# A change to a kernel

A Trainium2 kernel in Tile. Each change is traced through the code before it is run; then its result is given, and at the end why.

## The inputs

From the reference program:

~~~python
D_MODEL = 1024
BATCH = 1
SEQ = 256
DEPTH = 2
HEAD_DIM = 64
SB_HEADS = 8
MOBA_HEADS = 8
SB_WIDTH = SB_HEADS * HEAD_DIM
MOBA_WIDTH = MOBA_HEADS * HEAD_DIM
SB_Q_BLOCK = 128
MOBA_BLOCK = 256
MOBA_TOPK = 3
MOBA_Q_CHUNK = 128
ROPE_THETA = 500000.0
ROPE_DIM = HEAD_DIM // 4
D_FF = -(-8 * D_MODEL // (3 * 256)) * 256
DEEPNORM_ALPHA = (2 * DEPTH) ** 0.25
DEEPNORM_BETA = (8 * DEPTH) ** -0.25
LN_EPS = 1e-5
IN_COLS = 3 * SB_WIDTH + 3 * MOBA_WIDTH + 2 * D_MODEL
kernel_name = "hybrid_stickbreaking_moba_swiglu_deepnorm"
_drawn_inputs = setup_inputs
def setup_inputs(seed: int = 0) -> dict:
    key = jax.random.key(seed)
    ks = jax.random.split(key, 12)
    nrm = lambda k, shape, s: jax.random.normal(k, shape, jnp.float32) * s
    L = DEPTH
    return {
        "x": jax.random.normal(ks[0], (BATCH, SEQ, D_MODEL), jnp.float32),
        "w_in": nrm(ks[1], (L, D_MODEL, IN_COLS), D_MODEL ** -0.5),
        "w_branch_sb": nrm(ks[2], (L, SB_WIDTH, D_MODEL), SB_WIDTH ** -0.5),
        "w_branch_moba": nrm(ks[3], (L, MOBA_WIDTH, D_MODEL), MOBA_WIDTH ** -0.5),
        "w_out": nrm(ks[4], (L, D_MODEL, D_MODEL), D_MODEL ** -0.5 * DEEPNORM_BETA),
        "ln_mix_g": 1.0 + nrm(ks[5], (L, D_MODEL), 0.02),
        "ln_mix_b": nrm(ks[6], (L, D_MODEL), 0.02),
        "w_ffn_gate": nrm(ks[7], (L, D_MODEL, D_FF), D_MODEL ** -0.5),
        "w_ffn_up": nrm(ks[8], (L, D_MODEL, D_FF), D_MODEL ** -0.5),
        "w_ffn_down": nrm(ks[9], (L, D_FF, D_MODEL), D_FF ** -0.5 * DEEPNORM_BETA),
        "ln_ffn_g": 1.0 + nrm(ks[10], (L, D_MODEL), 0.02),
        "ln_ffn_b": nrm(ks[11], (L, D_MODEL), 0.02),
    }
def setup_inputs(seed=0):
    import zlib
    import numpy as np
    out = dict(_drawn_inputs(seed))
    spreads = {}
    factors = {}
    for name, (base, spread) in spreads.items():
        noise = np.random.default_rng([zlib.crc32(name.encode()), seed]).standard_normal(out[name].shape)
        drawn = base * np.exp(spread * noise) if base else spread * noise
        out[name] = __import__('jax').numpy.asarray(drawn.astype(out[name].dtype))
    for name, factor in factors.items():
        out[name] = (out[name] * factor).astype(out[name].dtype)
    return out
~~~

## The kernel

This version passes the check below.

~~~python
from contextlib import ExitStack
import concourse.bass as bass
import concourse.tile as tile
from concourse import mybir
from concourse._compat import with_exitstack
F32 = mybir.dt.float32
F32R = mybir.dt.float32r
AF = mybir.ActivationFunctionType
OP = mybir.AluOpType
AX = mybir.AxisListType
PSUM = bass.MemoryType.PSUM
P = 128
DEPTH = 2
D = 1024
S = 256
KC = D // P
DH = 64
WIDTH = 512
NPAIR = 4
D_FF = 2816
NFC = D_FF // P
ROPE = 16
THETA = 500000.0
ALPHA = (2 * DEPTH) ** 0.25
EPS = 1e-5
NEG = -1e30
GCOLS = 1024
NG_LAYER = 122
EARLY = [*range(8), 8, 14, 9, 15, 20, 24, 21, 25, *range(10, 14), *range(16, 20), 22, 23, *range(26, 40)]
NACT = 12
NWIDE = 4
NTOK_FC = 4
class Weave:
    def __init__(self):
        self.t = self.act_t = self.dve_t = self.pool_t = 0.0
        self.sides = []
        self.busy = False
    def act(self, e, n, f, *args, **kw):
        f(*args, **kw)
        self.act_t = max(self.act_t, e) + n / 1200.0 + ACT_FIXED
        return self.act_t + HOP
    def dve(self, e, n, f, *args, **kw):
        f(*args, **kw)
        self.dve_t = max(self.dve_t, e) + n / 960.0 + DVE_FIXED
        return self.dve_t + HOP
    def pool(self, e, f, *args, **kw):
        f(*args, **kw)
        self.pool_t = max(self.pool_t, e) + 0.3
        return self.pool_t + HOP
    def add(self, gen, due=0.0, last=False):
        side = [gen, due]
        self.sides.insert(len(self.sides) if last or not self.sides else len(self.sides) - 1, side)
        return side
    def _step(self, side):
        self.busy = True
        try:
            side[1] = next(side[0])
        except StopIteration:
            self.sides.remove(side)
        self.busy = False
    def tick(self):
        if self.busy:
            return
        for side in list(self.sides):
            while side in self.sides and side[1] <= self.t:
                self._step(side)
    def start(self, gen):
        side = self.add(gen)
        if not self.busy:
            self._step(side)
        return side
    def finish(self, sides):
        left = [s for s in sides if s in self.sides]
        while left:
            side = min(left, key=lambda s: s[1])
            self._step(side)
            left = [s for s in left if s in self.sides]
class WeightStream:
    def __init__(self, nc, pool, w, total, weave, rings):
        self.nc, self.pool, self.w, self.total, self.weave = nc, pool, w, total, weave
        self.loaded, self.split = 0, NWHOLE
        self.done = -1
        self.current = 0
        self.rings = rings
        self._lay()
        self.dma_t = 1.7
        self.raw, self.parts, self.there, self.ready = {}, {}, {}, {}
    def _lay(self):
        self.place, self.after, there, c = [], [], [], 0
        for g in range(self.total):
            c += (shift(g % NG_LAYER) - c) % LINES
            if c + GCOLS > RING:
                c = shift(g % NG_LAYER)
            hit = [m for m, b in there if b < c + GCOLS and c < b + GCOLS]
            there = [(m, b) for m, b in there if m not in hit] + [(g, c)]
            self.place.append(c)
            self.after.append(max(hit, default=-1))
            c += GCOLS
    def _pieces(self, g):
        n = 2 if g < 4 else 1
        c = GCOLS // n
        return [slice(i * c, (i + 1) * c) for i in range(n)]
    def load(self, upto, between=lambda g, i: None):
        while self.loaded < min(upto, self.total):
            g = self.loaded
            t = self.pool.tile([P, GCOLS], F32, tag="raw", name=f"raw{g}", bufs=NRAW)
            for i, sl in enumerate(self._pieces(g)):
                self.nc.sync.dma_start(t[:, sl], self.w[place(g), :, sl])
                between(g, i)
            self.raw[g] = t
            self.dma_t = max(self.dma_t, self.ready.get(g - NRAW, 0.0) + 0.5) + 1.46
            self.there[g] = self.dma_t + 1.0
            self.loaded += 1
    def line(self):
        nc, weave = self.nc, self.weave
        while self.split < self.total:
            g = self.split
            ahead = g - self.current
            if self.after[g] > self.done:
                yield weave.t + 0.1
                continue
            if ahead >= LEAD and max(weave.dve_t, weave.act_t) > weave.t + BACKLOG:
                yield weave.t + 0.2
                continue
            self.load(g + NRAW)
            if ahead > 0:
                yield self.there[g]
            hi, lo = (ring[:, self.place[g]:self.place[g] + GCOLS] for ring in self.rings)
            t = self.raw.pop(g)
            n = GCOLS // len(self._pieces(g))
            for sl in self._pieces(g):
                e = weave.act(self.there[g], n, nc.scalar.copy, hi[:, sl], t[:, sl])
            if g - self.current > 0:
                yield e
            for sl in self._pieces(g):
                e = weave.dve(e, n, nc.vector.tensor_sub, lo[:, sl], t[:, sl], hi[:, sl].bitcast(F32))
            self.parts[g], self.ready[g] = (hi, lo), e
            self.split += 1
            self.load(g + 1 + NRAW)
    def used(self, g):
        self.done = max(self.done, g)
    def take(self, g):
        self.current = max(self.current, g)
        while self.split <= g:
            self.weave._step(self.side)
        self.weave.t = max(self.weave.t, self.ready[g])
        return self.parts[g]
LINES = 64
RING = 10 * GCOLS + LINES
NRAW = 6
NWHOLE = 2
X_AFTER = {(0, 1): ((1, 0), (0, 1)), (1, 1): ((1, 1), (0, 2)), (2, 1): ((1, 2),)}
NSPLIT = 10
HOLD = 8
N_WARM = 6
LEAD = 2
BACKLOG = 0.37
HOP = 0.21
ACT_FIXED = 0.08
DVE_FIXED = 0.06
MARGIN = 0.29
def place(g):
    l, r = divmod(g, NG_LAYER)
    return l * NG_LAYER + (EARLY[r] if r < len(EARLY) else r)
def shift(r):
    if 8 <= r < 16 or 24 <= r < 48 or 64 <= r < 100:
        return 16
    return 0
@with_exitstack
def hybrid_trunk_kernel(ctx: ExitStack, tc: tile.TileContext, w, xT_in, x_in, ln_in,
                        ident_in, mask_in, rope_in, out):
    nc = tc.nc
    big = ctx.enter_context(tc.tile_pool(name="big", bufs=1))
    wpool = ctx.enter_context(tc.tile_pool(name="wpool", bufs=1))
    acts = ctx.enter_context(tc.tile_pool(name="acts", bufs=NACT))
    const = ctx.enter_context(tc.tile_pool(name="const", bufs=1))
    work = ctx.enter_context(tc.tile_pool(name="work", bufs=1))
    small = ctx.enter_context(tc.tile_pool(name="small", bufs=2))
    psM = ctx.enter_context(tc.tile_pool(name="psM", bufs=2, space=PSUM))
    psC = ctx.enter_context(tc.tile_pool(name="psC", bufs=2, space=PSUM))
    psB = ctx.enter_context(tc.tile_pool(name="psB", bufs=2, space=PSUM))
    ctx.enter_context(tc.manual_schedule())
    def unit(name, shape, dt=F32):
        return acts.tile(shape, dt, tag="u4", name=name)
    def pair_tiles(name, shape):
        return tuple(unit(f"{name}_{n}", shape, F32R) for n in ("hi", "lo"))
    def small_work(name, shape):
        return work.tile(shape, F32, tag="T", name=name, bufs=3)
    def wide_work(name, dt=F32):
        return work.tile([P, 2, 384], dt, tag="A", name=name, bufs=NWIDE)
    def bankM(name, shape):
        return psM.tile(shape, F32, tag="M", name=name)
    def bankC(name, shape):
        return psC.tile(shape, F32, tag="C", name=name)
    taken = [False]
    def banksB(name):
        return psB.tile([P, 2, 512], F32, tag="B", name=name)
    def turnB():
        while taken[0]:
            yield weave.t + 0.1
        taken[0] = True
    few = big.tile([P, 32], F32, name="few")
    zero, mhalf = few[:, 0:1], few[:, 1:2]
    xT_hi = big.tile([P, KC, S], F32R, name="xT_hi")
    xT_lo = big.tile([P, KC, S], F32R, name="xT_lo")
    xs = [big.tile([P, D], F32, name=f"x{t}") for t in range(2)]
    whi = big.tile([P, RING], F32R, name="whi")
    rope = big.tile([P, 2, 2, ROPE], F32, name="rope")
    wlo = big.tile([P, RING], F32R, name="wlo")
    weave = Weave()
    ws = WeightStream(nc, wpool, w, DEPTH * NG_LAYER, weave, (whi, wlo))
    act, dve, pool = weave.act, weave.dve, weave.pool
    xT_raw = [unit(f"xT_raw{t}", [P, KC, P]) for t in range(2)]
    ident = const.tile([P, P], F32, name="ident")
    ends = const.tile([P, 384], F32, name="ends")
    mask = const.tile([P, 2, P], F32, name="mask")
    warm = small.tile([P, 1], F32, tag="nmu", name="warm")
    nc.gpsimd.memset(ends, 0.0)
    nc.gpsimd.memset(ends[:, P - 1::2 * P], 1.0)
    nc.vector.memset(zero, 0.0)
    nc.vector.memset(mhalf, -0.5)
    nc.scalar.activation(warm, zero, AF.Sigmoid)
    idle = unit("idle", [P, 512], F32R)
    nc.vector.memset(idle.bitcast(F32), 0.0)
    busy = bankC("busy", [P, 512])
    for i in range(N_WARM):
        nc.tensor.matmul(busy, idle[:, :P], idle, start=True, stop=True)
    def load_xT(t, ks):
        nc.sync.dma_start(xT_raw[t][:, ks, :], xT_in[:, t, ks, :])
    def split_xT(t, ks):
        n = (ks.stop - ks.start) * P
        hi = xT_hi[:, ks, t * P:(t + 1) * P]
        e = act(ws.dma_t, n, nc.scalar.copy, hi, xT_raw[t][:, ks, :])
        dve(e, n, nc.vector.tensor_sub, xT_lo[:, ks, t * P:(t + 1) * P], xT_raw[t][:, ks, :], hi.bitcast(F32))
    kcs = [slice(0, 2), slice(2, 4), slice(4, 8)]
    ws.side = weave.add(ws.line(), last=True)
    load_xT(0, kcs[0])
    def between(g, i):
        for t, k in X_AFTER.get((g, i), ()):
            load_xT(t, kcs[k])
    ws.load(4, between)
    for k in range(2):
        for t in range(2):
            split_xT(t, kcs[k])
    for k in range(4, KC, 2):
        split_xT(0, slice(k, k + 2))
        ws.take(k // 2)
        split_xT(1, slice(k, k + 2))
    weave.t = 4.5
    def late_loads():
        nc.sync.dma_start(ident, ident_in)
        nc.sync.dma_start(rope, rope_in)
        nc.sync.dma_start(mask, mask_in)
        yield 60.0
        for t in range(2):
            nc.sync.dma_start(xs[t], x_in[t * P:(t + 1) * P, :])
    weave.add(late_loads(), 12.0)
    def mm(o, a, b, start, stop):
        nc.tensor.matmul(o, a, b, start=start, stop=stop)
        n = 1
        for d in b.shape[1:]:
            n *= d
        weave.t += (max(n, 256) / 2400.0 + 0.002) * a.shape[0] / P
    def mm3(o, s_hi, s_lo, m_hi, m_lo, start, stop):
        mm(o, s_hi, m_hi, start, False)
        mm(o, s_hi, m_lo, False, False)
        mm(o, s_lo, m_hi, False, stop)
        weave.tick()
    def transpose(o, a):
        nc.tensor.transpose(o, a, ident)
        weave.t += 0.11
    def pe_after(e):
        weave.t = max(weave.t, e)
    def pe_done():
        return weave.t + HOP
    def split_line(hi, lo, src, n, e):
        e = act(e, n, nc.scalar.copy, hi, src)
        yield e
        return dve(e, n, nc.vector.tensor_sub, lo, src, hi.bitcast(F32))
    def split_to(hi, lo, src, n):
        return weave.start(split_line(hi, lo, src, n, pe_done()))
    def whole(o, g, t, first):
        raw = ws.raw[g].rearrange("p (k c) -> p k c", k=2)
        for k in range(2):
            nc.tensor.matmul(o, xT_raw[t][:, 2 * g + k, :], raw[:, k, :], start=first and k == 0, stop=False)
            weave.t += 4 * WIDTH / 2400.0
            weave.tick()
    def tok_major(o, g, t, first, last, k0):
        if g < NWHOLE:
            return whole(o, g, t, first)
        hi, lo = ws.take(g)
        hi = hi.rearrange("p (k c) -> p k c", k=2)
        lo = lo.rearrange("p (k c) -> p k c", k=2)
        for k in range(2):
            ts = slice(t * P, (t + 1) * P)
            mm3(o, xT_hi[:, k0 + k, ts], xT_lo[:, k0 + k, ts], hi[:, k, :], lo[:, k, :],
                first and k == 0, last and k == 1)
    def both_tokens(name, g0, put):
        acc = [banksB(f"{name}{t}")[:, 0, :] if g0 == 4 else bankM(f"{name}{t}", [P, WIDTH]) for t in range(2)]
        order = ((0, 0), (1, 0), (0, 1), (1, 1), (0, 2), (1, 2), (0, 3)) if g0 <= 4 else \
            ((0, 0), (0, 1), (0, 2), (1, 0), (1, 1), (0, 3), (1, 2))
        for t, k in order + ((1, 3),):
            tok_major(acc[t], g0 + k, t, k == 0, k == 3, 2 * k)
            if t == 1:
                ws.used(g0 + k)
            if k == 3:
                put(t, acc[t])
    def feat_major(o, g):
        hi, lo = ws.take(g)
        hi = hi.rearrange("p (k c) -> p k c", k=KC)
        lo = lo.rearrange("p (k c) -> p k c", k=KC)
        for k in range(KC):
            mm3(o, hi[:, k, :], lo[:, k, :], xT_hi[:, k, :], xT_lo[:, k, :], k == 0, k == KC - 1)
        ws.used(g)
    def token_out(o, g, t, s_hi, s_lo, first, last):
        hi, lo = ws.take(g)
        ts = slice(t * P, (t + 1) * P)
        for c0, ps in o:
            cs = slice(c0, c0 + ps.shape[-1])
            mm3(ps, s_hi[:, ts], s_lo[:, ts], hi[:, cs], lo[:, cs], first, last)
    ROWS = [slice(h * DH, (h + 1) * DH) for h in range(2)]
    def scaled_line(hi, lo, src, n, c, e):
        e = act(e, n, nc.scalar.activation, hi, src, AF.Copy, scale=c)
        yield e
        return dve(e, n, nc.vector.scalar_tensor_tensor, lo, src, c, hi.bitcast(F32), op0=OP.mult, op1=OP.subtract)
    def rope_line(name, ps, t, put):
        tmp = small_work(f"{name}_tok{t}", [P, 8, DH])
        e = act(pe_done(), WIDTH, nc.scalar.copy, tmp, ps.rearrange("p (h d) -> p h d", d=DH))
        yield e
        half = ROPE // 2
        a = small.tile([P, 8, ROPE], F32, tag="ra", name=f"{name}_ra{t}", bufs=1)
        b = small.tile([P, 8, ROPE], F32, tag="rb", name=f"{name}_rb{t}", bufs=1)
        cc = rope[:, t, 0, None, :].to_broadcast([P, 8, ROPE])
        s0 = rope[:, t, 1, None, :half].to_broadcast([P, 8, half])
        s1 = rope[:, t, 1, None, half:].to_broadcast([P, 8, half])
        mul = nc.vector.tensor_mul
        dve(e, P, mul, a, tmp[:, :, :ROPE], cc)
        dve(e, P // 2, mul, b[:, :, :half], tmp[:, :, half:ROPE], s0)
        dve(e, P // 2, mul, b[:, :, half:], tmp[:, :, :half], s1)
        e = dve(e, 2 * P, nc.vector.tensor_add, tmp[:, :, :ROPE], a, b)
        yield e + MARGIN
        tp = bankC(f"{name}_tp{t}", [P, NPAIR, P])
        flat = tmp.rearrange("p h d -> p (h d)")
        pe_after(e)
        for p in range(NPAIR):
            transpose(tp[:, p, :], flat[:, p * P:(p + 1) * P])
        yield pe_done()
        yield from put(tp, slice(t * P, (t + 1) * P), pe_done())
    PARTS = ((0, P), (P, 384))
    def scores(name, q, k, m, p0):
        ss = [banksB(f"{name}_s{j}") for j in range(2)]
        for j, s in enumerate(ss):
            for qs, ks in ((slice(0, P), slice(0, P)), (slice(P, S), slice(0, S))):
                for n, (a, b) in enumerate(((0, 0), (0, 1), (1, 0))):
                    for h, r in enumerate(ROWS):
                        mm(s[:, h, qs.start:qs.start + ks.stop], q[a][r, p0 + j, qs], k[b][r, p0 + j, ks],
                           n == 0, n == 2)
        e = pe_done()
        yield e
        ends_ = []
        for s in ss:
            diag = s.rearrange("p h (a c) -> p h a c", c=256)[:, :, :, :P]
            ends_.append(dve(e, 512, nc.vector.tensor_add, diag, diag,
                             mask[:, m, None, None, :].to_broadcast([P, 2, 2, P])))
        return ss, ends_
    def weighted(name, d, wts, v, oT, es, due=None):
        yield max(es) + MARGIN
        pTs = [banksB(f"{name}_pT{j}") for j in range(2)]
        pe_after(max(es))
        for pT, wt in zip(pTs, wts):
            for h in range(2):
                for c in range(3):
                    cs = slice(c * P, (c + 1) * P)
                    transpose(pT[:, h, cs], wt[:, h, cs])
        e = pe_done()
        yield e
        for j in range(2):
            parts = [wide_work(f"{name}_p{n}{j}", F32R) for n in ("hi", "lo")]
            e = yield from split_line(*parts, pTs[j][:, :, :384], 768, e)
            if j == 1:
                taken[0] = False
            weave.start(product_line(f"{name}_o{j}", 2 * d + j, parts, v, oT, e, due))
    def product_line(name, p, parts, v, oT, e, due):
        yield e + MARGIN
        while due is not None and len(due) < 2:
            yield weave.t + 0.1
        pe_after(e)
        o = bankC(name, [P, 2, S])
        for h in range(2):
            va, vb = (x[:, 2 * p + h].rearrange("p a c -> p (a c)") for x in v)
            for n, part in enumerate(parts):
                mm(o[:, h, :], va, part[:, h, :S], h == n == 0, False)
            for n, part in enumerate(parts):
                mm(o[:, h, P:], vb, part[:, h, S:], False, h == n == 1)
        e = pe_done()
        yield e
        if not oT:
            oT.extend(pair_tiles(name[:4] + "o", [P, NPAIR, S]))
        low = small_work(f"{name}_low", [P, 2, S])
        both = small_work(f"{name}_both", [P, S])
        e = act(e, 2 * S, nc.scalar.copy, low[:DH], o[DH:])
        yield e
        for h, r in enumerate(ROWS):
            e = dve(e, S, nc.vector.tensor_add, both[r], o[:DH, h, :], low[:DH, h, :])
        yield e
        yield from split_line(oT[0][:, p, :], oT[1][:, p, :], both, S, e)
    def sb_line(name, d, q, q_there, ps, v, oT, done):
        k = work.tile([P, 2, 2, S], F32R, tag="sbk", name=f"{name}k")
        k = [k[:, n] for n in range(2)]
        e = yield from split_line(*k, ps, WIDTH, pe_done())
        e = max(e, q_there[0])
        yield e + MARGIN
        yield from turnB()
        pe_after(e)
        ss, es = yield from scores(name, q, k, 0, 0)
        ws_, fs = [], []
        for s, e in zip(ss, es):
            yield e
            keep, beta = (wide_work(f"{name}_{n}{len(ws_)}") for n in ("keep", "beta"))
            e1 = act(e, 768, nc.scalar.activation, keep, s[:, :, :384], AF.Sigmoid, scale=-1.0)
            e2 = act(e, 768, nc.scalar.activation, beta, s[:, :, :384], AF.Sigmoid)
            e1 = weave.pool(e1, nc.gpsimd.memset, keep[:, :, P - 1::2 * P], 0.0)
            ws_.append((keep, beta))
            fs.append((e1, e2))
        done.append(name)
        es = []
        for (keep, beta), (e1, e2) in zip(ws_, fs):
            yield e1
            for h in range(2):
                back = keep[:, h, ::-1]
                dve(e1, 2 * 384, nc.vector.tensor_tensor_scan, back, back, ends[:, ::-1], 1.0, OP.mult, OP.add)
            w, nxt = (x.rearrange("p h c -> p (h c)") for x in (beta, keep))
            es.append(dve(e2, 768, nc.vector.tensor_mul, w[:, :767], w[:, :767], nxt[:, 1:]))
        yield from weighted(name, d, [beta for _, beta in ws_], v, oT, es)
    def mb_line(name, d, q, k, v, oT, before, done, scored):
        while len(before) < 2:
            yield weave.t + 0.1
        while len(scored) < d:
            yield weave.t + 0.1
        yield from turnB()
        scored.append(name)
        ss, es = yield from scores(name, q, k, 1, 2 * d)
        work_, fs = [], []
        for s, e in zip(ss, es):
            nmax = small.tile([P, 2, 2], F32, tag="nmax", name=f"{name}_nmax{len(fs)}")
            for n, (a, b) in enumerate(PARTS):
                e = dve(e, 2 * (b - a), nc.vector.tensor_reduce, nmax[:, :, n], s[:, :, a:b],
                        axis=AX.X, op=OP.max, negate=True)
            work_.append((s, nmax))
            fs.append(e)
        exs, es = [], []
        for (s, nmax), e in zip(work_, fs):
            yield e
            ssum = small.tile([P, 2, 2], F32, tag="ssum", name=f"{name}_ssum{len(es)}")
            ex = wide_work(f"{name}_e{len(es)}")
            for h in range(2):
                for n, (a, b) in enumerate(PARTS):
                    e = act(e, b - a + 300, nc.scalar.activation, ex[:, h, a:b], s[:, h, a:b], AF.Exp,
                            bias=nmax[:, h, n:n + 1], accum_out=ssum[:, h, n:n + 1])
            exs.append((ex, ssum))
            es.append(e)
        done.append(name)
        fs = []
        for (ex, ssum), e in zip(exs, es):
            yield e
            rec = small.tile([P, 2, 2], F32, tag="rec", name=f"{name}_rec{len(fs)}")
            e = dve(e, 32, nc.vector.reciprocal, rec, ssum)
            for n, (a, b) in enumerate(PARTS):
                e = dve(e, 2 * (b - a), nc.vector.tensor_mul, ex[:, :, a:b], ex[:, :, a:b],
                        rec[:, :, n:n + 1].to_broadcast([P, 2, b - a]))
            fs.append(e)
        yield from weighted(name, d, [ex for ex, _ in exs], v, oT, fs, scored)
    halves = [slice(h * 512, (h + 1) * 512) for h in range(2)]
    def residual(e, x, cs, ps, sum_out=None):
        return dve(e, cs.stop - cs.start, nc.vector.scalar_tensor_tensor, x[:, cs], x[:, cs], ALPHA, ps,
                   op0=OP.mult, op1=OP.add, accum_out=sum_out)
    def scale_shift(e, x, cols, sub, op, scale, g, b, e_scale):
        for c in cols:
            dve(e, c.stop - c.start, nc.vector.scalar_tensor_tensor, x[:, c], x[:, c], sub, g[:, c],
                op0=op, op1=OP.mult)
        for c in cols:
            e = dve(e_scale, c.stop - c.start, nc.vector.scalar_tensor_tensor, x[:, c], x[:, c], scale,
                    b[:, c], op0=OP.mult, op1=OP.add)
            yield c, e
    def norm_line(name, t, junk, gb):
        x = xs[t]
        st = small.tile([P, 2], F32, tag="st", name=f"{name}_st{t}")
        nmu = small.tile([P, 1], F32, tag="nmu", name=f"{name}_nmu{t}")
        ve = small.tile([P, 1], F32, tag="ve", name=f"{name}_ve{t}")
        e = pe_done()
        for h in range(2):
            e = residual(e, x, halves[h], junk[:, h, :], st[:, h:h + 1])
        e = dve(e, 16, nc.vector.tensor_scalar, nmu, st[:, 0:1], st[:, 1:2], -1.0 / D, op0=OP.add, op1=OP.mult)
        e2 = act(e, D + 100, nc.scalar.activation, junk, x.rearrange("p (h c) -> p h c", h=2), AF.Square,
                 bias=nmu, accum_out=ve)
        e2 = pool(e2, nc.gpsimd.tensor_scalar, ve, ve, 1.0 / D, EPS, op0=OP.mult, op1=OP.add)
        e2 = pool(e2, nc.gpsimd.tensor_tensor, ve, ve, mhalf, op=OP.pow)
        ends = [e for _, e in scale_shift(e, x, halves, nmu, OP.add, ve, *gb, e2)]
        for h in range(2):
            yield ends[h] + MARGIN
            tp = bankC(f"{name}_tp{t}{h}", [P, 4, P])
            pe_after(ends[h])
            for j in range(4):
                transpose(tp[:, j, :], x[:, (4 * h + j) * P:(4 * h + j + 1) * P])
            ks = slice(h * 4, (h + 1) * 4)
            ts = slice(t * P, (t + 1) * P)
            e = pe_done()
            yield e
            xT_ready[t] = yield from split_line(xT_hi[:, ks, ts], xT_lo[:, ks, ts], tp, 512, e)
    xT_ready = [0.0, 0.0]
    def last_norm(name, t, banks, gb, down):
        x = xs[t]
        st = small.tile([P, 3, 6], F32, tag="bn", name=f"{name}_bn{t}", bufs=1)
        mv = small.tile([P, 2], F32, tag="mv", name=f"{name}_mv{t}", bufs=1)
        ve = small.tile([P, 1], F32, tag="ve", name=f"{name}_ve{t}")
        cols = [slice(c0, c0 + ps.shape[-1]) for c0, ps in banks]
        if t == 0:
            down(banks)
        for i, (c0, ps) in enumerate(banks):
            if t == 1:
                down([(c0, ps)])
            residual(pe_done(), x, cols[i], ps)
            e = dve(0.0, cols[i].stop - c0, nc.vector.bn_stats, st[:, i, :], x[:, cols[i]])
        e = dve(e, 16, nc.vector.bn_aggr, mv, st[:, :len(banks), :])
        e2 = pool(e, nc.gpsimd.tensor_scalar, ve, mv[:, 1:2], EPS, None, op0=OP.add)
        e2 = pool(e2, nc.gpsimd.tensor_tensor, ve, ve, mhalf, op=OP.pow)
        for c, _ in scale_shift(e, x, cols, mv[:, 0:1], OP.subtract, ve, *gb, e2):
            nc.sync.dma_start(out[t * P:(t + 1) * P, c], x[:, c])
    def v_parts(name):
        return [unit(f"{name}{t}", [P, 2 * NPAIR, 2, DH], F32R) for t in range(2)]
    def split_v(v, ps):
        split_to(v[:, :, 0, :], v[:, :, 1, :], ps.rearrange("p (h c) -> p h c", c=DH), WIDTH)
    def load_gb(l, i):
        tiles = []
        for j in range(2):
            a = unit(f"ln{l}{i}{j}", [P, D])
            nc.sync.dma_start(a, ln_in[4 * l + 2 * i + j].partition_broadcast(P))
            tiles.append(a)
        return tiles
    norms = []
    for l in range(DEPTH):
        G = l * NG_LAYER
        L = f"l{l}"
        v_sb = v_parts(L + "vsb")
        q_mb = pair_tiles(f"{L}qmb", [P, NPAIR, S])
        def put_qmb(tp, ts, e):
            return scaled_line(*(q[:, :, ts] for q in q_mb), tp, WIDTH, 0.125, e)
        ropes = []
        def put_v(t, ps):
            split_v(v_sb[t], ps)
        def put_q(t, ps):
            ropes.append(weave.start(rope_line(L + "qmb", ps, t, put_qmb)))
        if l == 0:
            both_tokens(f"{L}pv", G, put_v)
            both_tokens(f"{L}pq", G + 4, put_q)
        else:
            for t in range(2):
                weave.finish(norms[:t + 1])
                pe_after(xT_ready[t])
                for j, put in enumerate((put_v, put_q)):
                    ps = bankM(f"{L}pvq{j}{t}", [P, WIDTH])
                    for i in range(4):
                        g = G + 4 * j + i
                        tok_major(ps, g, t, i == 0, i == 3, 2 * i)
                        if t == 1:
                            ws.used(g)
                    put(t, ps)
        sides, sigmoids, exps, gates, waiting = [], [], [], [], []
        o_sb, o_mb, scored = [], [], []
        def sb_pairs(d, g):
            q = work.tile([P, 2, 2, S], F32R, tag="sbq", name=f"{L}sbq{d}")
            q, there = [q[:, n] for n in range(2)], [0.0]
            def q_line(ps):
                there[0] = 1e9
                there[0] = yield from scaled_line(*q, ps, WIDTH, 0.125, pe_done())
            for n, name in enumerate("qk"):
                ps = bankM(f"{L}p{name}{d}", [P, 2, S])
                for j in range(2):
                    feat_major(ps[:, j, :], g + 2 * n + j)
                if n == 0:
                    first = weave.start(q_line(ps))
            weave.finish([first])
            sides.append(weave.start(sb_line(f"{L}sb{d}", d, q, there, ps, v_sb, o_sb, sigmoids)))
        def gate(c, g):
            if c % 2 == 0:
                gates.append(unit(f"{L}gate{c // 2}", [P, 2, 2, S]))
            ps = bankM(f"{L}pg{c}", [P, 2, S])
            for b in range(2):
                feat_major(ps[:, b, :], g + b)
            dst = gates[c // 2][:, c % 2]
            if len(exps) == 2:
                act(pe_done(), 512, nc.scalar.activation, dst, ps, AF.Sigmoid)
            else:
                act(pe_done(), 512, nc.scalar.copy, dst, ps)
                waiting.append(dst)
        sb_pairs(0, G + 8)
        sb_pairs(1, G + 12)
        k_mb = pair_tiles(f"{L}kmb", [P, NPAIR, S])
        def put_kmb(tp, ts, e):
            return split_line(*(k[:, :, ts] for k in k_mb), tp, WIDTH, e)
        both_tokens(f"{L}pk", G + 16, lambda t, ps: ropes.append(weave.start(rope_line(L + "kmb", ps, t, put_kmb))))
        v_mb = v_parts(L + "vmb")
        both_tokens(f"{L}pu", G + 20, lambda t, ps: split_v(v_mb[t], ps))
        gate(0, G + 24)
        weave.finish(ropes)
        for d in range(2):
            sides.append(weave.add(mb_line(f"{L}mb{d}", d, q_mb, k_mb, v_mb, o_mb, sigmoids, exps, scored)))
        for c in range(1, KC):
            gate(c, G + 24 + 2 * c)
        weave.finish(sides)
        for dst in waiting:
            act(0.0, 512, nc.scalar.activation, dst, dst, AF.Sigmoid)
        gb = load_gb(l, 0)
        m_t = [pair_tiles(f"{L}m{i}", [P, 4, S]) for i in range(2)]
        def m_parts(c):
            return m_t[c // 4][0][:, c % 4, :], m_t[c // 4][1][:, c % 4, :]
        for c in range(KC):
            g = G + 40 + c
            hi, lo = ws.take(g)
            hi = hi.rearrange("p (b k n) -> p b k n", b=2, k=4)
            lo = lo.rearrange("p (b k n) -> p b k n", b=2, k=4)
            ps = bankM(f"{L}pb{c}", [P, 2, S])
            for b, o in enumerate((o_sb, o_mb)):
                for k in range(4):
                    mm3(ps[:, b, :], hi[:, b, k, :], lo[:, b, k, :],
                        o[0][:, k, :], o[1][:, k, :], k == 0, k == 3)
            ws.used(g)
            mt = small_work(f"{L}mt{c}", [P, 2, S])
            dve(pe_done(), 512, nc.vector.tensor_mul, mt, gates[c // 2][:, c % 2], ps)
            e = dve(0.0, S, nc.vector.tensor_add, mt[:, 0, :], mt[:, 0, :], mt[:, 1, :])
            weave.add(split_line(*m_parts(c), mt[:, 0, :], S, e), e)
        norms = []
        for t in range(2):
            acc = banksB(f"{L}pw{t}")
            for c in range(KC):
                token_out([(512 * h, acc[:, h, :]) for h in range(2)], G + 48 + c, t, *m_parts(c), c == 0, c == KC - 1)
                if t == 1:
                    ws.used(G + 48 + c)
            norms.append(weave.start(norm_line(f"{L}a", t, acc, gb)))
        h_t = [pair_tiles(f"{L}h{i}", [P, 4, S]) for i in range((NFC + 3) // 4)]
        def h_parts(c):
            return h_t[c // 4][0][:, c % 4, :], h_t[c // 4][1][:, c % 4, :]
        def h_line(name, ps, j, t):
            sg = small_work(name, [P, 256])
            e = act(pe_done(), 256, nc.scalar.activation, sg, ps[:, :256], AF.Sigmoid)
            yield e
            dve(e, 256, nc.vector.tensor_mul, sg, sg, ps[:, :256])
            e = dve(e, 256, nc.vector.tensor_mul, sg, sg, ps[:, 256:])
            yield e + MARGIN
            tp = bankC(name + "T", [P, 2, P])
            pe_after(e)
            for i in range(2):
                transpose(tp[:, i, :], sg[:, i * P:(i + 1) * P])
            ts = slice(t * P, (t + 1) * P)
            e = pe_done()
            yield e
            yield from split_line(h_t[0][0][:, 2 * j:2 * j + 2, ts], h_t[0][1][:, 2 * j:2 * j + 2, ts], tp, 256, e)
        def swiglu_line(name, ps, hi, lo):
            sg = small_work(name, [P, S])
            e = act(pe_done(), S, nc.scalar.activation, sg, ps[:, 0, :], AF.Sigmoid)
            yield e
            dve(e, S, nc.vector.tensor_mul, sg, sg, ps[:, 0, :])
            e = dve(e, S, nc.vector.tensor_mul, sg, sg, ps[:, 1, :])
            yield e
            yield from split_line(hi, lo, sg, S, e)
        sides = []
        for t in range(2):
            weave.finish(norms[:t + 1])
            pe_after(xT_ready[t])
            for j in range(2):
                ps = bankM(f"{L}pft{t}{j}", [P, 512])
                for i in range(4):
                    g = G + 56 + 4 * j + i
                    tok_major(ps, g, t, i == 0, i == 3, 2 * i)
                    if t == 1:
                        ws.used(g)
                sides.append(weave.start(h_line(f"{L}sg{t}{j}", ps, j, t)))
        for c in range(NTOK_FC, NFC):
            ps = bankM(f"{L}pf{c}", [P, 2, S])
            for b in range(2):
                feat_major(ps[:, b, :], G + 56 + 2 * c + b)
            weave.start(swiglu_line(f"{L}sf{c}", ps, *h_parts(c)))
        weave.finish(sides)
        gb = load_gb(l, 1)
        acc = [banksB(f"{L}pd{t}") for t in range(2 if l < DEPTH - 1 else 1)]
        banks = [[(512 * h, a[:, h, :]) for h in range(2)] for a in acc]
        if l == DEPTH - 1:
            banks.append([(0, bankM(f"{L}pe0", [P, 512])), (512, bankM(f"{L}pe1", [P, 512])[:, :256]),
                          (768, bankC(f"{L}pe2", [P, 512])[:, :256])])
        g = G + 100
        for c in range(NFC - HOLD):
            for t in range(2):
                token_out(banks[t], g + c, t, *h_parts(c), c == 0, False)
            ws.used(g + c)
        norms = []
        for t in range(2):
            def down(part, t=t):
                for c in range(NFC - HOLD, NFC):
                    token_out(part, g + c, t, *h_parts(c), False, c == NFC - 1)
                    if t == 1:
                        ws.used(g + c)
            if l < DEPTH - 1:
                down(banks[t])
                norms.append(weave.start(norm_line(f"{L}b", t, acc[t], gb)))
            else:
                last_norm(f"{L}b", t, banks[t], gb, down)
        weave.finish(norms[:1])
def _granules(a, l):
    import numpy as np
    def blk(wt, k0, nk, c0, n):
        return wt[k0 * P:(k0 + nk) * P, c0:c0 + n].reshape(nk, P, n).transpose(1, 0, 2)
    w_in, w_o = a["w_in"][l], a["w_out"][l]
    w_br = (a["w_branch_sb"][l], a["w_branch_moba"][l])
    w_g, w_u, w_d = a["w_ffn_gate"][l], a["w_ffn_up"][l], a["w_ffn_down"][l]
    gr = []
    for c0 in (1024, 1536):
        gr += [blk(w_in, 2 * i, 2, c0, 512) for i in range(4)]
    qk = [[blk(w_in, 0, KC, c0 + p * P, P) for c0 in (0, 512)] for p in range(NPAIR)]
    k_mb, v_mb = ([blk(w_in, 2 * i, 2, c0, 512) for i in range(4)] for c0 in (2048, 2560))
    gate = [[blk(w_in, 0, KC, c0 + c * P, P) for c0 in (3072, 4096)] for c in range(KC)]
    for part in (qk[0], k_mb, qk[1], v_mb, qk[2], gate[0], qk[3], *gate[1:]):
        gr += part
    for c in range(KC):
        gr.append(np.stack([blk(wb, 0, 4, c * P, P) for wb in w_br], axis=1))
    gr += [blk(w_o, c, 1, 0, D) for c in range(KC)]
    for j in range(2):
        gr += [np.concatenate([blk(m, 2 * i, 2, j * 256, 256) for m in (w_g, w_u)], axis=2)
               for i in range(4)]
    for c in range(NTOK_FC, NFC):
        gr += [blk(m, 0, KC, c * P, P) for m in (w_g, w_u)]
    gr += [blk(w_d, c, 1, 0, D) for c in range(NFC)]
    assert len(gr) == NG_LAYER
    return [g.reshape(P, GCOLS) for g in gr]
def _constants():
    import numpy as np
    f = np.float32
    i = np.arange(P)
    ident = np.eye(P, dtype=f)
    sb = np.where(i[None, :] < i[:, None], f(0), f(NEG)).astype(f)
    mb = np.where(i[None, :] <= i[:, None], f(0), f(NEG)).astype(f)
    mask = np.stack([sb, mb], axis=1)
    inv_freq = f(THETA) ** (-np.arange(0, ROPE, 2, dtype=f) / f(ROPE))
    ang = np.arange(S, dtype=f)[:, None] * inv_freq[None, :]
    cos, sin = np.cos(ang), np.sin(ang)
    rope = np.stack([np.concatenate([cos, cos], 1), np.concatenate([-sin, sin], 1)], axis=1)
    rope = rope.reshape(2, P, 2, ROPE).transpose(1, 0, 2, 3)
    return ident, mask, rope.astype(f)
_OUTS = [((1, S, D), "float32")]
def kernel(**inputs):
    import numpy as _np
    import concourse.bacc as _bacc
    import concourse.tile as _tile
    from concourse import mybir as _mybir
    from concourse.bass_utils import run_bass_kernel_spmd as _run
    a = {n: _np.asarray(v) for n, v in inputs.items()}
    x = a["x"].reshape(S, D)
    ident, mask, rope = _constants()
    named = {
        "w": _np.stack([g for l in range(DEPTH) for g in _granules(a, l)]),
        "xT": x.reshape(2, P, KC, P).transpose(3, 0, 2, 1),
        "x": x,
        "ln": _np.stack([a[n][l] for l in range(DEPTH)
                         for n in ("ln_mix_g", "ln_mix_b", "ln_ffn_g", "ln_ffn_b")]),
        "ident": ident, "mask": mask, "rope": rope,
    }
    nc = _bacc.Bacc("TRN2", target_bir_lowering=False, num_devices=1)
    arrays, args = {}, []
    for name, v in named.items():
        v = _np.ascontiguousarray(v)
        arrays[f"in_{name}_dram"] = v
        args.append(nc.dram_tensor(f"in_{name}_dram", v.shape, _mybir.dt.from_np(v.dtype), kind="ExternalInput").ap())
    outs = []
    for i, (shape, dtype) in enumerate(_OUTS):
        dt = _mybir.dt.from_np(_np.dtype(dtype))
        outs.append(nc.dram_tensor(f"out_{i}_dram", shape, dt, kind="ExternalOutput").ap())
    with _tile.TileContext(nc) as tc:
        hybrid_trunk_kernel(tc, *args, outs[0].rearrange("b s d -> (b s) d"))
    r = _run(nc, [arrays], core_ids=[0])
    return r.results[0]["out_0_dram"]
~~~

## The check

Each version is built for the chip and then run in the instruction-level simulator with its race detector on. The run must end, and the outputs must be finite and agree with the reference within bounds. A version can fail by a data race, a semaphore race, a deadlock, NaN or inf, wrong values, a read of memory that it has not written, or a refusal by the build. The simulator fills memory that was never written with NaN and refuses most reads of bytes that still belong to an earlier tile. Tile gives a tile its slot at its first write; tiles of one tag take their slots in the order in which the code first writes them, while other ready work may be reordered; a deadlock over slots is found when the kernel is built. The race detector takes semaphore waits and drains, with what follows from them, as order. Queue order serves between TensorE's matmuls and transposes, except in the row-tile case below; on another engine it does not order a compute instruction's write after an earlier compute instruction's read, whatever the distance. It also counts as data races, when nothing orders them, two engines on one PSUM bank and 32-partition quadrant, reads included; two matmuls from different row tiles of one tiling mode into one bank and quadrant; and two Pool instructions in which different Q7 cores both read or both write the same 16 partitions, the cores being counted from each operand's start partition. A wait on an engine's compute instruction covers its earlier compute instructions. Most reads of SBUF or PSUM bytes last written under another tensor's name are refused, padding included.

## Change 1, to the kernel above

~~~diff
--- before.py
+++ after.py
@@ -28,7 +28,7 @@
 NG_LAYER = 122
 EARLY = [*range(8), 8, 14, 9, 15, 20, 24, 21, 25, *range(10, 14), *range(16, 20), 22, 23, *range(26, 40)]
 NACT = 12
-NWIDE = 4
+NWIDE = 2
 NTOK_FC = 4
 class Weave:
     def __init__(self):
@@ -187,12 +187,12 @@
     def small_work(name, shape):
         return work.tile(shape, F32, tag="T", name=name, bufs=3)
     def wide_work(name, dt=F32):
-        return work.tile([P, 2, 384], dt, tag="A", name=name, bufs=NWIDE)
+        return work.tile([P, 2, 2, 384], dt, tag="A", name=name, bufs=NWIDE)
     def bankM(name, shape):
         return psM.tile(shape, F32, tag="M", name=name)
     def bankC(name, shape):
         return psC.tile(shape, F32, tag="C", name=name)
-    taken = [False]
+    taken, busyC = [False], [0.0]
     def banksB(name):
         return psB.tile([P, 2, 512], F32, tag="B", name=name)
     def turnB():
@@ -375,8 +375,9 @@
         e = pe_done()
         yield e
         for j in range(2):
-            parts = [wide_work(f"{name}_p{n}{j}", F32R) for n in ("hi", "lo")]
-            e = yield from split_line(*parts, pTs[j][:, :, :384], 768, e)
+            parts = work.tile([P, 2, 6, P], F32R, tag="A", name=f"{name}_p{j}", bufs=NWIDE)
+            e = yield from split_line(parts[:, :, ::2], parts[:, :, 1::2],
+                                      pTs[j][:, :, :384].rearrange("p h (a c) -> p h a c", c=P), 768, e)
             if j == 1:
                 taken[0] = False
             weave.start(product_line(f"{name}_o{j}", 2 * d + j, parts, v, oT, e, due))
@@ -384,25 +385,32 @@
         yield e + MARGIN
         while due is not None and len(due) < 2:
             yield weave.t + 0.1
+        while busyC[0] > weave.t:
+            yield busyC[0]
+        busyC[0] = 1e9
         pe_after(e)
-        o = bankC(name, [P, 2, S])
-        for h in range(2):
+        os = [bankC(f"{name}{h}", [P, 2, 2, P]) for h in range(2)]
+        for h, o in enumerate(os):
+            o = o.rearrange("p a n c -> p (a n c)")
             va, vb = (x[:, 2 * p + h].rearrange("p a c -> p (a c)") for x in v)
-            for n, part in enumerate(parts):
-                mm(o[:, h, :], va, part[:, h, :S], h == n == 0, False)
-            for n, part in enumerate(parts):
-                mm(o[:, h, P:], vb, part[:, h, S:], False, h == n == 1)
+            mm(o, va, parts[:, h, :4].rearrange("p a c -> p (a c)"), True, False)
+            mm(o[:, S:], vb, parts[:, h, 4:].rearrange("p a c -> p (a c)"), False, True)
         e = pe_done()
         yield e
         if not oT:
             oT.extend(pair_tiles(name[:4] + "o", [P, NPAIR, S]))
-        low = small_work(f"{name}_low", [P, 2, S])
-        both = small_work(f"{name}_both", [P, S])
-        e = act(e, 2 * S, nc.scalar.copy, low[:DH], o[DH:])
+        low = small_work(f"{name}_low", [P, 2, 2, P])
+        both = small_work(f"{name}_both", [P, 2, P])
+        for h, o in enumerate(os):
+            e = act(e, S, nc.scalar.copy, low[:DH, h], o[DH:, :, 0, :])
         yield e
-        for h, r in enumerate(ROWS):
-            e = dve(e, S, nc.vector.tensor_add, both[r], o[:DH, h, :], low[:DH, h, :])
+        for h, o in enumerate(os):
+            dve(e, S, nc.vector.tensor_add, low[:DH, h], o[:DH, :, 1, :], low[:DH, h])
+        for h, o in enumerate(os):
+            e = dve(e, S, nc.vector.tensor_add, both[ROWS[h]], o[:DH, :, 0, :], low[:DH, h])
+        busyC[0] = e
         yield e
+        both = both.rearrange("p a c -> p (a c)")
         yield from split_line(oT[0][:, p, :], oT[1][:, p, :], both, S, e)
     def sb_line(name, d, q, q_there, ps, v, oT, done):
         k = work.tile([P, 2, 2, S], F32R, tag="sbk", name=f"{name}k")
@@ -416,7 +424,8 @@
         ws_, fs = [], []
         for s, e in zip(ss, es):
             yield e
-            keep, beta = (wide_work(f"{name}_{n}{len(ws_)}") for n in ("keep", "beta"))
+            two = wide_work(f"{name}_kb{len(ws_)}")
+            keep, beta = two[:, 0], two[:, 1]
             e1 = act(e, 768, nc.scalar.activation, keep, s[:, :, :384], AF.Sigmoid, scale=-1.0)
             e2 = act(e, 768, nc.scalar.activation, beta, s[:, :, :384], AF.Sigmoid)
             e1 = weave.pool(e1, nc.gpsimd.memset, keep[:, :, P - 1::2 * P], 0.0)
@@ -452,7 +461,7 @@
         for (s, nmax), e in zip(work_, fs):
             yield e
             ssum = small.tile([P, 2, 2], F32, tag="ssum", name=f"{name}_ssum{len(es)}")
-            ex = wide_work(f"{name}_e{len(es)}")
+            ex = wide_work(f"{name}_e{len(es)}")[:, 0]
             for h in range(2):
                 for n, (a, b) in enumerate(PARTS):
                     e = act(e, b - a + 300, nc.scalar.activation, ex[:, h, a:b], s[:, h, a:b], AF.Exp,
~~~

### Trace

1. The hunks, in order.
   - `NWIDE` goes from 4 to 2: slots of tag "A" in pool `work`.
   - `wide_work` doubles its tile to `[P, 2, 2, 384]`. `taken, busyC = [False], [0.0]` adds a Python list read by the weaver.
   - `weighted`: one `[P, 2, 6, P]` F32R tile of tag "A" replaces a hi/lo pair, with hi in even blocks and lo in odd blocks.
   - `product_line`: a wait loop on `busyC`; two "C" PSUM banks per product in place of one; four matmuls in place of eight; two ACT copies and four DVE adds; `busyC[0] = e`.
   - `sb_line`: keep and beta become halves of one tile.
   - `mb_line`: `ex` is half 0 of a wide tile.

2. Space. The old "A" tag took 4 × 2·384·4 = 12288 bytes per partition. The new one takes 2 × 2·2·384·4 = 12288, and `parts` is 2·6·128·4 = 6144, the same slot size. PSUM stays at 2 + 2 + 4 = 8 banks. `low` is `[P,2,2,P]`, 2048 bytes, and `both` is 1024, both as before. Closed.

3. Does the interleaved product compute the same thing? Score columns for one head are block 0 = q0×k0, block 1 = q1×k0, block 2 = q1×k1, and `transpose(pT[:, h, cs], wt[:, h, cs])` keeps that order.
   - `parts[:, h, :4]` is hi0, lo0, hi1, lo1. Times `va` it fills `o` as (a=0,n=0), (0,1), (1,0), (1,1), which is 512 fp32 or one 2 KiB bank.
   - `parts[:, h, 4:]` is hi2, lo2 and adds into `o[:, S:]`, which is a=1, n=0 and 1.
   - The first matmul has start True over the whole bank. The second has start False on columns already written, so it accumulates, as the Trainium skill's PSUM page states for the written bits.
   - Each head has its own bank, so one start cannot clear the other's bits. The arithmetic closes.

4. The evacuation. `low[:DH, h]` gets lo(v)×hi(w) from `o[DH:, :, 0, :]`. Then `o[:DH, :, 1, :]`, hi(v)×lo(w), is added, then `o[:DH, :, 0, :]`. Only lo×lo is dropped, which is tiny. Each DVE add has one PSUM and one SBUF input, which satisfies the PSUM page's limit of one PSUM input. `both[ROWS[h]]` writes all 128 partitions. Closed.

5. The halves of the wide tile. `keep = two[:, 0]` is `[P,2,384]` with contiguous h and c, so `"p h c -> p (h c)"` still yields 768 columns. The Pool memset touches SBUF only. `ex` uses half 0, whose 768 columns are all written by the four activations. Closed.

6. The new wait. The lines are:
   `while busyC[0] > weave.t:` / `yield busyC[0]` / `busyC[0] = 1e9`.
   The yielded number becomes the line's due time: `side[1] = next(side[0])`. `tick` resumes a side only under `side[1] <= self.t`. Question: can a second product line run this loop while the first holds `busyC[0] == 1e9`? If so, its due becomes 1e9, and the later `busyC[0] = e` does not lower a due already stored.

7. Can anything else resume it? `finish` steps only the sides handed to it. `sides` holds the `sb_line` and `mb_line` handles; the handle of `weave.start(product_line(...))` is discarded. `weave.t` advances by fractions of a microsecond or to finite engine times, never to 1e9. The existing `there[0] = 1e9` of `q_line` is no rescue: it is not a yielded due, and `pe_after` never sees it because `weave.finish([first])` ends that line first. A product line that yields 1e9 is therefore never resumed.

8. Does the overlap happen? Take mb0, which passes `due = scored`; its product lines wait in `while due is not None and len(due) < 2`.
   - Call T the tick at which mb0 resumes in j=1 after its ACT copy. It emits the DVE subtract (768/960 + 0.06 + 0.21 ≈ 1.07), so e ≈ T + 1.07. It then sets `taken[0] = False` and adds product 1. Busy is True, so `start` only adds it.
   - mb1 comes next in the sides list and polls every 0.1. It passes `turnB`, appends to `scored` (length now 2) and emits 24 score matmuls of about 0.054 each: `weave.t` ≈ T + 1.3.
   - Product 0 was added about 2 us earlier and its `e + MARGIN` is past, so it sits in the `due` poll. It is in the same tick's copied list. It sees length 2, sets `busyC[0] = 1e9` and emits four matmuls (2 × (0.215 + 0.109) ≈ 0.65): `weave.t` ≈ T + 1.95. It yields `pe_done()` ≈ T + 2.16.

9. The next tick, after one `mm3` of a gate (about 0.33), is at T + 2.28. Product 0 emits its two ACT copies (about 0.59 + 0.21) and yields about T + 3.0. It has not reached `busyC[0] = e`. Product 1 is then stepped: its first yield is e + MARGIN ≈ T + 1.36, already past, so the inner while of `tick` steps it again at once. `len(due)` is 2. `busyC[0]` is 1e9, above `weave.t`, so it yields 1e9.
   About 1.6 us of extra DVE backlog before T would be needed to miss this window, and the weight line holds its lead back at `BACKLOG = 0.37`. If product 0 were itself delayed by a finite `busyC`, product 1 would become due alongside it, and the second of the two would still collide.

10. The other pairs. For sb lines `due` is None. Product 1 becomes due about 2.0 us after product 0 (0.72 + 0.21 + 0.86 + 0.21), while product 0 holds 1e9 for about 1.7 us plus tick rounding. That is close, and may or may not lose a line. For mb1 the length is already 2, with the same spacing. These are only additional chances.

11. What the lost line leaves. mb0 product 1 has p = 2·0 + 1 = 1, the only writer of `oT[0][:, 1, :]` and `oT[1][:, 1, :]` of `o_mb`. Product 0 creates the pair through `if not oT`, so the list is not empty and Python raises nothing. Its `parts` tile has no reader but its own split, so its slot is freed and mb1 can go on. mb1's own lines start after product 0 has stored a finite `busyC`, so the trace continues.

12. The read. The branch loop executes `mm3(ps[:, b, :], hi[:, b, k, :], lo[:, b, k, :], o[0][:, k, :], o[1][:, k, :], ...)` for b = 1, k = 0..3. At k = 1 the moving operand is 256 columns that no instruction wrote under that tile's name. The pair lives in tag "u4" of `acts`, whose 12 slots carried earlier tiles, so the bytes are another tile's or never written.

13. Slots of "C" and "A". Rope lines also use "C" and do not consult `busyC`, so a product holding both banks can meet a rope's tile. Whether that becomes a cycle over slots depends on how `manual_schedule` treats a first write whose slot is read later in the text; those lines are left out. It remains a possible build-time deadlock, weaker than the finding.

14. Weighing. The arithmetic, operands and space close. The `busyC` loop stores 1e9 as a due time, and mb0's two product lines, released together by `scored`, meet it with more than a microsecond to spare. The forecast is a read of `o_mb` columns that were never written. A slot deadlock at the build is the second possibility, and a pass would need the timing estimate to be wrong everywhere.

Verdict before the run: it reads memory that it has not written, or goes out of bounds (chance of passing: 9 in 100).

### Result

The version read memory that it had not written, or went out of bounds.

~~~text
RuntimeError: Attempt to read data for sbuf tensor l0sbo_hi_694 (id: 70) accessed memory that's uninitialized
~~~

## Trying a fix

Step 6 found the mechanism: a product line that stores 1e9 as its due never resumes. The message's l0sbo_hi belongs to layer 0's o_sb, so the lost line is one of the sb products of step 10, while step 14 had forecast o_mb.

~~~diff
--- before.py
+++ after.py
@@ -387,5 +387,5 @@
             yield weave.t + 0.1
         while busyC[0] > weave.t:
-            yield busyC[0]
+            yield weave.t + 0.1
         busyC[0] = 1e9
         pe_after(e)
~~~

The waiting line now polls a finite due and sees the later busyC[0] = e, so every product line can write its columns. No line given to finish waits on busyC, so this adds no endless Python loop. The revived products need two C banks and keep their A slots longer, while mb1's second ex tile or a rope tile wants a slot. A slot deadlock is the main risk, though the queued releases mostly come first. Chance of passing: 74 in 100.

The patched version passed the check.

The run confirms that a polled due lets every product line finish before its output is read, and that no slot deadlock arises in this build; the patched version was not run on a chip. The patch cures the fault and gives up nothing of change 1: the two-bank products, the four matmuls and the `busyC` turn all stay. The code shows no other line that yields a 1e9.

## Why change 1 failed

The rule comes from the code: a yielded value is stored once as a fixed resume time, and a later, lower `busyC[0]` does not change it. A line that waits on such a flag must not yield the sentinel as its own due, unless something else lowers that due or steps the line; the patch makes the wait a poll. The kernel before the change had no `busyC` wait, and its product lines yielded only finite times. Which stick-breaking product was lost is not shown; likely a second one that found the first holding the banks.

A chip would be harmed too: the writes are absent from the program, so the matmuls would use stale bytes.

The trace in hindsight. Steps 6 and 7 decided it. The victim was misjudged: step 14's forecast of a read of `o_mb` columns did not come true. Step 10's "may or may not lose a line" is settled: a layer 0 stick-breaking line was lost.

Step 9's "yields about T + 3.0" is false: `e = act(e, S, ...)` feeds each HOP into the next copy, 2 × (0.293 + 0.21) ≈ 1.01, so about T + 3.17. The "About 1.6 us" of backlog that step 9 derives from it is then about 1.8. Step 10's "about 1.7 us" is likewise about 1.87, against 2.0 spacing before tick rounding.

Whether the mb0 loss of steps 8 and 9 also happened is not shown, since the run stopped at the stick-breaking read. Step 11's slot freeing rested on unseen builder lines. Step 13's build deadlock did not occur in this version; the patched version, with the same banks, has none either.

To carry over. When a generator-based emitter gains a busy flag with a huge sentinel, check whether a waiter yields that sentinel as its own resume time, and whether anything else forces the waiter to finish before its output is read.
